# A change to a kernel

A Trainium2 kernel in raw Bass. Each change is traced through the code before it is run; then its result is given, and at the end why.

## The inputs

From the reference program:

~~~python
D_MODEL = 1024
BATCH = 1
SEQ = 512
DEPTH = 2
N_MIXERS = 2
N_GDN_LAYERS = (DEPTH + N_MIXERS - 1) // N_MIXERS
N_MLA_LAYERS = DEPTH // N_MIXERS
GDN_HEADS = 8
GDN_HEAD_DIM = 128
GDN_KEY_DIM = GDN_HEADS * GDN_HEAD_DIM
GDN_VALUE_DIM = GDN_HEADS * GDN_HEAD_DIM
GDN_CONV = 4
GDN_CHUNK = 64
GDN_IN = 2 * GDN_KEY_DIM + 2 * GDN_VALUE_DIM + 2 * GDN_HEADS
MLA_HEADS = 8
MLA_NOPE = 128
MLA_ROPE = 64
MLA_V = 128
MLA_Q_RANK = 384
MLA_KV_RANK = 256
MLA_IN = MLA_Q_RANK + MLA_KV_RANK + MLA_ROPE
ROPE_THETA = 10000.0
Q_BLOCK = 128
D_FF = ((8 * D_MODEL + 3 * 256 - 1) // (3 * 256)) * 256
N_MOD = 6
EPS = 1e-6
CHUNK = 64
MEM_LEN = 256
NEG_INF = -1e30
A_Q_HEADS = 8
A_KV_HEADS = 2
A_HEAD_DIM = 64
A_WINDOW = 128
A_WIN_CHUNKS = A_WINDOW // CHUNK
A_WIDTH = A_Q_HEADS * A_HEAD_DIM
B_HEADS = 4
B_KEY_DIM = 128
B_VAL_DIM = 128
B_WIDTH = B_HEADS * B_VAL_DIM
ROT_BASE = 10000.0
C_WIDTH = D_MODEL
C_CONV = 3
X_HEADS = 4
X_HEAD_DIM = D_MODEL // X_HEADS
ODD_IN = 4 * C_WIDTH
def setup_inputs(seed=0):
    out = dict(first_inputs(seed))
    for name, value in second_inputs(seed + 1).items():
        if name != "x":
            out[name + "_2"] = value
    return out
def setup_inputs(seed=0):
    import zlib
    import numpy as np
    out = dict(_drawn_inputs(seed))
    spreads = {}
    factors = {'gdn_norm_g': 3.212,
     'mla_q_norm_g': 8.0,
     'mla_kv_norm_g': 6.393,
     'e_norm_2': 5.453,
     'e_sink_2': 64.0,
     'o_norm_2': 17.451,
     'o_conv_b_2': 64.0,
     'c_norm_2': 8.0,
     'c_mem_norm_2': 8.0,
     'final_norm_2': 29.912}
    for name, (base, spread) in spreads.items():
        noise = np.random.default_rng([zlib.crc32(name.encode()), seed]).standard_normal(out[name].shape)
        drawn = base * np.exp(spread * noise) if base else spread * noise
        out[name] = __import__('jax').numpy.asarray(drawn.astype(out[name].dtype))
    for name, factor in factors.items():
        out[name] = (out[name] * factor).astype(out[name].dtype)
    return out
~~~

## The kernel

This version passes the check below. Parts that the changes do not touch are left out, as marked.

~~~python
from contextlib import ExitStack, contextmanager
import numpy as np
import concourse.bass as bass
from concourse import mybir
ALU = mybir.AluOpType
ACT = mybir.ActivationFunctionType
AX_X = mybir.AxisListType.X
F32 = mybir.dt.float32
F32R = mybir.dt.float32r
I32 = mybir.dt.int32
P = 128
T = 512
TT = T // P
D = 1024
KD = D // P
# ... lines 16 to 18 left out
MEM = 256
# ... lines 20 to 27 left out
def tables():
# ... lines 29 to 50 left out
    ang = (inv[:, None] * np.arange(T, dtype=f)[None, :]).astype(f).astype(np.float64)
# ... lines 52 to 61 left out
    cols = np.stack([np.tile(inv_rope, 4),
                     np.tile(np.repeat(np.array([1.0, -1.0], f), 32), 2)], 1).astype(f)
    return square, wide, cols
VEC_A = [("ada_b0", 48), ("ada_b1", 48), ("c", 8), ("conv_w0", 8), ("conv_w1", 8), ("conv_w2", 8)]
VEC_B = [("mix0", 8), ("mix1", 8), ("ffn0", 8), ("ffn1", 8), ("gdn_norm", 1), ("q_norm", 3),
# ... lines 67 to 74 left out
SLAB0, USE0 = {}, {}
_s = _u = 0
for _name, _n in PLAN:
    SLAB0[_name], USE0[_name] = _s, _u
    _s += _n
    _u += {"ab": 0, "mla": 24}.get(_name, _n)
NORM_OF = {"mix0": 0, "ffn0": 1, "mix1": 2, "ffn1": 3, "e": 4, "x0": 5, "o": 6, "x1": 7}
# ... lines 82 to 88 stand in the diff
ADA_HEAD = 8
ADA_LAYER = 6 * D // ADA_COLS
class Own:
    def __init__(self, eng, sem):
        self.eng, self.sem, self.base, self.off, self.n = eng, sem, 0, 0, 0
    def __call__(self, ins):
        ins.then_inc(self.sem, 1)
        self.n += 1
        return self.n
    def settle(self, n=None):
        self.eng.wait_ge(self.sem, self.off + self.base + (self.n if n is None else n))
# ... lines 100 to 107 stand in the diff
        self.base, self.off, self.n = outer + per * count, 0, 0
def build(nc, a, out):
    ctx = ExitStack()
    with ctx:
        def sb(name, shape, dt=F32):
            return ctx.enter_context(nc.sbuf_tensor(name, shape, dt))
        def sem(name):
            return ctx.enter_context(nc.semaphore(name))
        xT = sb("xT", [P, KD, T])
        hH, hL = sb("hH", [P, KD, T], F32R), sb("hL", [P, KD, T], F32R)
# ... lines 118 to 125 left out
        WIDE = sb("WIDE", [P, 8, T])
        adaw = [WIDE[:, 4 * n:4 * n + 4].rearrange("p a (b t) -> p (a b) t", t=ADA_COLS) for n in range(2)]
        adaacc = sb("adaacc", [P, 2, ADA_COLS])
        A = sb("A", [P, 18, T])
# ... lines 130 to 139 left out
        at, col = 0, {}
        for group, base in ((VEC_A, 0), (VEC_B, P)):
            at = base
# ... lines 143 to 146 left out
        modT = sb("modT", [P, 2 * 48])
        gainA = sb("gainA", [P, 4, KD])
        zeros8, ones8 = sb("zeros8", [P, KD]), sb("ones8", [P, KD])
# ... lines 150 to 152 left out
        bc8 = sb("bc8", [P, 3, 8])
        cw = sb("cw", [P, 24, 4])
# ... lines 155 to 158 left out
        S = sb("S", [P, 2, P])
# ... lines 160 to 162 left out
        banks = [ctx.enter_context(nc.psum_tensor(f"bank{n}", [P, T], F32)) for n in range(8)]
        acc, SS, B3, B4, B5, B6, B7 = banks[:2], banks[2], *banks[3:]
        rstd, tn = B6, (B4, B5)
        w_loaded = [sem(f"w_loaded{n}") for n in range(2)]
        w_begun = sem("w_begun")
        w_high = sem("w_high")
        w_split = sem("w_split")
        slab_done = sem("slab_done")
# ... lines 171 to 177 stand in the diff
        rstd_ready, t_ready, hh_ready, h_ready = sem("rstd_ready"), sem("t_ready"), sem("hh_ready"), sem("h_ready")
        yt_ready, yh_ready, y_ready = sem("yt_ready"), sem("yh_ready"), sem("y_ready")
        mod_ready = sem("mod_ready")
        sc_ready, nm_ready, exp_done, pn_ready = sem("sc_ready"), sem("nm_ready"), sem("exp_done"), sem("pn_ready")
        tr_ready, pt_ready, pv_done = sem("tr_ready"), sem("pt_ready"), sem("pv_done")
        sil_ready, u_ready, vec_ready, f_norm = sem("sil_ready"), sem("u_ready"), sem("vec_ready"), sem("f_norm")
        r_vt, r_qk, r_vtok, r_sc, r_scm, r_pv, r_osq, r_oss, r_ors = (
            sem(f"r_{n}") for n in ("vt", "qk", "vtok", "sc", "scm", "pv", "osq", "oss", "ors"))
        x_memt, x_memp, x_memhi, x_vp, x_vtok, x_pv = (sem(f"x_{n}") for n in ("memt", "memp", "memhi", "vp", "vtok", "pv"))
        out_done = sem("out_done")
        g = {n: sem("g_" + n) for n in (
# ... lines 189 to 191 left out
        m = {n: sem("m_" + n) for n in (
# ... lines 193 to 199 left out
        def _(sp):
            def load(s, slot, src, kc, cols=P):
                if not isinstance(s, int) or s >= 2:
                    sp.wait_ge(w_split, s - 1)
                sp.dma_start(slab_view(stage[slot], kc, cols), src).then_inc(w_loaded[slot], 16)
            def load_ada(n, slot, layer, at):
                if not isinstance(n, int) or n >= 2:
                    sp.wait_ge(ada_summed, n - 1)
                src = a["ada_w"][layer].rearrange("(k p) (n c) -> n p k c", p=P, c=ADA_COLS)
                sp.dma_start(adaw[slot], src[at]).then_inc(ada_loaded[slot], 16)
# ... lines 210 to 214 left out
            def ffn_loads(f):
                for half in range(2):
# ... lines 217 to 220 left out
                    def turn(i, ada):
                        load(s0 + i * 2, 0, gate[i + HALF * half], KD)
                        load(s0 + i * 2 + 1, 1, up[i + HALF * half], KD)
                        if ada:
                            for j in range(2):
                                n = 12 * half + i * 2 + j
                                load_ada(ADA_LAYER + n, j, 1, n)
                    if f == 0:
                        with sp.Fori(0, 6) as i:
                            turn(i, True)
                        with sp.Fori(6, HALF) as i:
                            turn(i, False)
                    else:
                        with sp.Fori(0, HALF) as i:
                            turn(i, False)
# ... lines 236 to 269 stand in the diff
                for j in range(4):
                    load(SLAB0["gdn"] + i * 4 + j, j % 2, vin[i + 8 * j], KD)
            def head_ada(i):
                for j in range(2):
                    load_ada(ADA_HEAD + i * 2 + j, j, 0, ADA_HEAD + i * 2 + j)
            head_slabs(0)
            with sp.Fori(0, 7) as i:
# ... lines 277 to 320 left out
        def _(pool):
# ... lines 322 to 339 left out
        def _(pe):
            pe.sem_inc(tr_ready, 2)
            pe.sem_inc(pv_done, 2)
            def free(b, uses):
                pe.wait_ge(taken[b], uses + 1)
# ... lines 345 to 352 left out
            def slab(s, slot, uses, xh, xl, kc=KD, n=T):
                pe.wait_ge(w_split, s + 1)
                free(slot, uses)
                product(acc[slot], slot, xh, xl, kc, n).then_inc(slab_done, 1)
            def first_pair(which, s, uses):
# ... lines 358 to 360 left out
                for k in range(KD):
                    pe.wait_ge(h_ready, KD * NORM_OF[which] + k + 1)
                    for j in range(2):
                        h, l = slab_view(wH[j], KD)[:, k, :], slab_view(wL[j], KD)[:, k, :]
                        pe.matmul(acc[j][:], h, hH[:, k, :], start=k == 0, stop=False)
                        pe.matmul(acc[j][:], h, hL[:, k, :], start=False, stop=False)
                        mm = pe.matmul(acc[j][:], l, hH[:, k, :], start=False, stop=k == KD - 1)
                        if k == KD - 1:
                            mm.then_inc(slab_done, 1)
            def turn_over(bank, tiles, width=P):
# ... lines 371 to 380 stand in the diff
                pe.wait_ge(sq_ready, 9 * r + 1)
                pe.matmul(SS[:], ones, sq[:, 1, :], start=True, stop=False).then_inc(ss_done, 1)
            def squares(slot, count, last=False):
                pe.wait_ge(sq_ready, count)
                pe.matmul(SS[:], ones, sq[:, slot, :], start=False, stop=last).then_inc(ss_done, 1)
            def norm_squares(r):
                squares_first(r)
                squares(1, 9 * r + 1)
                for k in range(KD):
                    squares(k % 2, 9 * r + k + 2, k == KD - 1)
# ... lines 391 to 401 left out
            def ffn(f, r):
                for half in range(2):
                    name = f"f{f}{half}up"
                    s0, u0 = SLAB0[name], USE0[name]
                    def turn(i, ada, first=False):
                        if first:
                            first_pair(f"ffn{f}", s0, u0 // 2)
                        else:
                            for j in range(2):
                                slab(s0 + i * 2 + j, j, u0 // 2 + i, hH, hL)
                        if ada:
                            for j in range(2):
                                ada_group(ADA_LAYER + 12 * half + i * 2 + j, j)
# ... lines 415 to 417 left out
                    if f == 0:
                        with pe.Fori(peeled, 6) as i:
                            turn(i, True)
                        with pe.Fori(6, HALF) as i:
                            turn(i, False)
                    else:
                        with pe.Fori(peeled, HALF) as i:
                            turn(i, False)
# ... lines 426 to 432 stand in the diff
            pe.wait_ge(x_in, 16)
            xtok = A[:, 0:8].rearrange("p (t a) c -> p t (a c)", t=TT)
            for k in range(KD):
# ... lines 436 to 444 stand in the diff
                for k in range(KD):
                    h, l = slab_view(wH[k // 4], 4, 16)[:, k % 4], slab_view(wL[k // 4], 4, 16)[:, k % 4]
                    o, c = B3[:, 16 * t:16 * t + 16], slice(t * P, (t + 1) * P)
                    pe.matmul(o, hH[:, k, c], h, start=k == 0, stop=False)
                    pe.matmul(o, hL[:, k, c], h, start=False, stop=False)
                    mm = pe.matmul(o, hH[:, k, c], l, start=False, stop=k == KD - 1)
            mm.then_inc(slab_done, 2)
# ... lines 452 to 454 left out
            pe.matmul(B4[:, 32:64], table("chunk_of"), gflat, start=True, stop=True).then_inc(g["gsum"], 1)
            q, k_, v, gs, E, dec, attn, LT, X, XT, ktok, wT, Pm, vn = (A[:, n] for n in range(14))
            def head_sums(i, chunks):
                for c in chunks:
# ... lines 459 to 466 left out
                    if k == KD - 1:
                        mm.then_inc(slab_done, 1)
            def head_squares(i):
                for j, bank in enumerate((B3, B4)):
                    pe.wait_ge(g["sq"], i * 2 + j + 1)
                    pe.matmul(bank[:], ones, sq[:, j, :], start=True, stop=True).then_inc(g["ss"], 1)
            def head(i, ahead):
# ... lines 474 to 486 stand in the diff
                        c = slice(t * P, (t + 1) * P)
                        mm = pe.matmul(bank[:, c], k_[:, c], rhs[:, c], start=True, stop=True)
                    mm.then_inc(g["gram"], 1)
                pe.wait_ge(g["erow"], i + 1)
                turn_over(B6, [vraw[:, t * P:(t + 1) * P] for t in range(TT)])
                turn_over(B7, [k_[:, t * P:(t + 1) * P] for t in range(TT)]).then_inc(g["wtok"], 1)
                fill(7, 9)
                pe.wait_ge(g["xt"], i * LEVELS + 1)
                turn_over(B5, [XT[:, t * P:(t + 1) * P] for t in range(TT)]).then_inc(g["xp"], 1)
# ... lines 496 to 694 left out
            def cross(r):
                base = UNIT0[f"x{r}"]
# ... lines 697 to 700 left out
                def turn(i):
                    s0, u0 = SLAB0[f"x{r}"] + i * 6, USE0[f"x{r}"] // 2 + i * 3
                    for j in range(2):
                        slab(s0 + j, j, u0, memH, memL, n=MEM)
                    for j in range(2):
                        slab(s0 + 2 + j, j, u0 + 1, memH, memL, n=MEM)
                    if isinstance(i, int):
                        first_pair(f"x{r}", s0 + 4, u0 + 2)
                    else:
                        for j in range(2):
                            slab(s0 + 4 + j, j, u0 + 2, hH, hL)
                    free(0, u0 + 3)
                    free(1, u0 + 3)
                    for t in range(2):
                        for c in range(2):
                            mm = pe.transpose(B7[:, t * MEM + c * P:t * MEM + (c + 1) * P], vtx[:, c, t * P:(t + 1) * P], ident)
                    mm.then_inc(x_vp, 1)
                    def score(u, bank):
                        for c in range(2):
                            mm = pe.matmul(bank[:, 0:MEM], qx[:, c, u * P:(u + 1) * P], kx[:, c, :], start=c == 0, stop=c == 1)
                        return mm
                    def pv(u):
                        if u < TT - 1:
                            return
                        pe.wait_ge(x_vtok, r * 4 + i + 1)
                        for c in range(2):
                            pe.wait_ge(y_ready, 24 + 16 * r + i * 2 + c - 1)
                            for b in range(2):
                                mm = pe.matmul((SS, B7)[c][:], vx[:, b, c * P:(c + 1) * P], ptx[:, b, :], start=b == 0, stop=b == 1)
                            mm.then_inc(x_pv, 1)
                    attend(base + i * TT, TT, score, [2] * TT, pv)
# ... lines 732 to 750 left out
            for k in range(KD):
# ... lines 752 to 754 left out
                turn_over((B4, B5)[k % 2], [A[:, k, t * P:(t + 1) * P] for t in range(TT)]).then_inc(turned, 1)
        @block.scalar
        def _(act):
# ... lines 758 to 760 left out
            def inv_sqrt(ready, count, out, in_, mean, times=1.0, load=True):
                if load:
                    act.preload_act_table_set(LN_EXP)
                act.wait_ge(ready, count)
# ... lines 765 to 767 left out
            def square_x(k, slot, r, count):
                act.wait_ge(ss_done, 10 * r + count + 1)
                act.activation(sq[:, slot, :], xT[:, k, :], ACT.Square).then_inc(sq_ready, 1)
            def squares_of_x(r, before):
                for k in range(KD):
                    act.wait_ge(x_ready, before + k + 1)
# ... lines 774 to 782 stand in the diff
                        act.activation(hH[:, i * 2 + j, :], tn[j][:], ACT.Identity,
                                       bias=shift[:, bass.ds(i * 2 + j, 1)]).then_inc(hh_ready, 1)
            def residual(name, r):
                u0 = USE0[name] // 2
                with act.Fori(0, KD // 2) as i:
                    for j in range(2):
                        act.wait_ge(taken[j], u0 + i + 2)
                        square_x(i * 2 + j, j, r, i * 2 + j)
            def high_y(n, chunk, src=None):
# ... lines 792 to 794 left out
                act.activation(yH[:, chunk, :], src, ACT.Copy).then_inc(yh_ready, 1)
            YT_SKIP = [0]
            def copy_sum(b, s, out, func=ACT.Copy, n=T, wait=slab_done):
                if func == ACT.Silu:
                    act.preload_act_table_set(SILU)
                act.wait_ge(wait, s + 1)
                act.activation(out, acc[b][:, 0:n], func).then_inc(taken[b], 1)
            def ffn(f, r):
                for half in range(2):
                    s0, u0 = SLAB0[f"f{f}{half}up"], USE0[f"f{f}{half}up"] // 2
                    with act.Fori(0, HALF) as i:
                        copy_sum(0, s0 + i * 2, A[:, 0], ACT.Silu)
                        act.wait_ge(taken[1], u0 + i + 2)
                        act.activation(uH[:, i, :], A[:, 1], ACT.Copy).then_inc(sil_ready, 1)
# ... lines 809 to 821 stand in the diff
            own.settle()
            act.activation(tmp8[:, 3], tmp8[:, 3], ACT.Ln, bias=1.0).then_inc(g["sp"], 1)
            act.wait_ge(g["gsum"], 1)
            gc = B4[:, 0:32].rearrange("p (t h) -> p t h", h=8)
            act.activation(tmp8[:, 0], gc, ACT.Exp).then_inc(g["gexp"], 1)
# ... lines 827 to 841 left out
            def head_rnorms(i):
                for j, (bank, times) in enumerate(((B3, P ** -0.5), (B4, 1.0))):
                    inv_sqrt(g["ss"], i * 2 + j + 1, tb[:, j, :], bank[:], 1.0, times, load=j == 0).then_inc(g["rn"], 1)
            def head(i, ahead):
# ... lines 846 to 851 left out
                act.activation(wT, B3[:], ACT.Copy, scale=-1.0).then_inc(g["wt"], 1)
                if ahead:
                    act.preload_act_table_set(SILU)
                for c in range(8):
                    rows, tile = slice(64 * (c % 2), 64 * (c % 2) + 64), slice(c // 2 * P, (c // 2 + 1) * P)
                    act.wait_ge(g["v_ps"], i * 8 + c + 1)
                    act.activation(vn[rows, tile], B4[rows, tile], ACT.Copy).then_inc(g["vn"], 1)
# ... lines 859 to 866 left out
                inv_sqrt(g["oss"], i + 1, ors, B7[:], 1.0 / P, load=not ahead).then_inc(g["ors"], 1)
# ... lines 868 to 880 left out
            head(7, False)
            residual("gdn_out", 1)
            norm("ffn0", modT[:, 24:32])
            ffn(0, 2)
            act.wait_ge(mod_ready, 2)
# ... lines 886 to 895 stand in the diff
            inv_sqrt(m["ss"], 3, tb[:, 0, :], B3[:], 1.0 / 384).then_inc(m["rs"], 1)
            inv_sqrt(m["ss"], 5, tb[:, 1, :], B4[:], 1.0 / 256, load=False).then_inc(m["rs"], 1)
            act.wait_ge(slab_done, SLAB0["mla_in"] + 6)
            for j in range(5):
                act.wait_ge(m["c"], j + 2)
                act.activation(hH[:, j, :], A[:, j], ACT.Copy).then_inc(m["chi"], 1)
            def attend(base, units, scale, widths, sink=None, pt=None):
                for u in range(units + 1):
                    if u < units:
# ... lines 905 to 907 left out
                        act.wait_ge(nm_ready, base + u + 1)
                        act.wait_ge(tr_ready, base + u + 1)
                        ins = act.activation(A[:, PROB[u % 2], 0:n], (B3, B4)[u % 2][:, 0:n], ACT.Exp, scale=scale,
                                             bias=nm[:, u % 2:u % 2 + 1], accum_out=esum[:, u % 2:u % 2 + 1])
# ... lines 912 to 914 left out
                    if u >= 1:
                        w = u - 1
                        act.wait_ge(tr_ready, base + w + 3)
                        n = widths[w] * P
                        if pt is None:
                            act.wait_ge(pv_done, base + w + 1)
                            act.activation(A[:, PT[w % 2], 0:n], (B5, B6)[w % 2][:, 0:n], ACT.Copy).then_inc(pt_ready, 1)
                        else:
                            act.activation(pt(w), (B5, B6)[w % 2][:, 0:n].rearrange("p (b c) -> p b c", c=P),
                                           ACT.Copy).then_inc(pt_ready, 1)
            qn, kn = A[:, 0:2], A[:, 3:5]
            with act.Fori(0, 4) as i:
                for n in range(2):
                    copy_sum(n, i * 5 + n, qn[:, n], wait=m["part"])
                for n in range(2):
                    copy_sum(n, i * 5 + 2 + n, kn[:, n], wait=m["part"])
                copy_sum(0, i * 5 + 4, A[:, 6], wait=m["part"])
                copy_sum(1, SLAB0["mla"] + i * 2 + 1, A[:, 7])
                base = UNIT0["mla"] + i * 8
# ... lines 934 to 955 left out
            with act.Fori(0, 4) as i:
# ... lines 957 to 960 left out
                act.activation(A[:, 14, 0:TT * 64].rearrange("p (t c) -> p t c", c=64), vtk[:, i // 2], ACT.Copy).then_inc(m["g"], 1)
# ... lines 962 to 964 left out
            def memory_rows(r):
                mtok = A[:, 8:12].rearrange("p (t a) c -> p t (a c)", t=2)
                dump = A[:, 12:14].rearrange("p a c -> p (a c)")
                act.dma_start(mtok, a["mem_2"][0].rearrange("(t p) d -> p t d", p=P)).then_inc(mem_in, 16)
                act.wait_ge(mem_in, 16 * (r + 1))
# ... lines 970 to 977 left out
            def memory_high(r):
                for n in range(4):
                    act.wait_ge(x_memp, r * 4 + n + 1)
                    for k in range(2):
                        f = 2 * n + k
                        act.activation(memH[:, f], (B3, B7)[n % 2][:, k * MEM:(k + 1) * MEM], ACT.Copy,
                                       scale=col[f"cm{r}"][:, f:f + 1]).then_inc(x_memhi, 1)
            memory_rows(0)
            with act.Fori(0, 4) as i, own.each(i, 1, 4):
# ... lines 987 to 990 left out
                act.activation(A[:, 3], B7[:], ACT.Copy).then_inc(r_vtok, 1)
                act.wait_ge(r_pv, i * 4 + 4)
                act.activation(sq[:, 0, :], B5[:], ACT.Square).then_inc(r_osq, 1)
                inv_sqrt(r_oss, i + 1, tb[:, 1, :], B6[:], 1.0 / P).then_inc(r_ors, 1)
                high_y(20 + i, 4 + i)
# ... lines 996 to 1006 stand in the diff
                           pt=lambda u: A[:, 5:7, u * P:(u + 1) * P])
# ... lines 1008 to 1013 stand in the diff
            YT_SKIP[0] = 16
            memory_rows(1)
            with act.Fori(0, 8) as i:
                s = SLAB0["o"] + i * 4
                copy_sum(0, s, A[:, 0])
                copy_sum(1, s + 1, A[:, 1])
# ... lines 1020 to 1026 left out
            for k in range(KD):
                act.wait_ge(turned, 9 + k + 1)
                act.activation(otok[:, :, k * P:(k + 1) * P], (B4, B5)[k % 2][:].rearrange("p (t c) -> p t c", c=P),
                               ACT.Copy).then_inc(turned_out, 1)
# ... lines 1031 to 1034 left out
        def _(dve):
            own = Own(dve, dve_own)
            for b in range(2):
                dve.sem_inc(taken[b], 1)
# ... lines 1039 to 1044 left out
            def ada_sum(n, half, slot, rows=range(KD)):
                if 0 in rows:
                    dve.wait_ge(ada_loaded[slot], (half + 1) * 16)
                for k in rows:
                    if k == 0:
                        ins = dve.tensor_scalar(adaacc[:, slot], adaw[slot][:, 0], cT[:, 0:1], None, ALU.mult)
                    else:
                        own.settle()
                        ins = dve.scalar_tensor_tensor(out=adaacc[:, slot], in0=adaw[slot][:, k], scalar=cT[:, k:k + 1],
                                                       in1=adaacc[:, slot], op0=ALU.mult, op1=ALU.add)
                    if k < KD - 1:
# ... lines 1056 to 1064 stand in the diff
                own(dve.scalar_tensor_tensor(out=gainA[:, n], in0=modT[:, at:at + 8], scalar=1.0, in1=gain,
                                             op0=ALU.add, op1=ALU.mult))
            def norm(which, gain, shift):
# ... lines 1068 to 1084 stand in the diff
                s0, u0 = SLAB0[name], USE0[name]
                if squares:
                    zero_squares()
                with dve.Fori(0, KD // 2) as i:
                    for j in range(2):
                        k = i * 2 + j
                        dve.wait_ge(slab_done, s0 + i * 2 + j + 1)
                        dve.scalar_tensor_tensor(out=xT[:, k, :], in0=acc[j][:], scalar=gate[:, bass.ds(k, 1)], in1=xT[:, k, :],
                                                 op0=ALU.mult, op1=ALU.add).then_inc(taken[j], 1)
            def low_y(n, chunk, src=None):
                dve.wait_ge(yh_ready, n + 1)
                dve.tensor_tensor(yL[:, chunk, :], yt[:] if src is None else src, yH[:, chunk, :].bitcast(F32),
                                  ALU.subtract).then_inc(y_ready, 1)
                dve.wait_ge(y_ready, n + 1)
            def ffn(f):
                for half in range(2):
                    s0, u0 = SLAB0[f"f{f}{half}up"], USE0[f"f{f}{half}up"] // 2
                    done = HALF * (2 * f + half)
                    def turn(i, ada):
                        n0 = ADA_LAYER + 12 * half
                        if ada:
                            for j in range(2):
                                ada_sum(n0 + i * 2 + j, n0 // 2 + i, j)
                        dve.wait_ge(taken[0], u0 + i + 2)
                        dve.wait_ge(slab_done, s0 + i * 2 + 2)
                        dve.tensor_tensor(A[:, 1], acc[1][:], A[:, 0], ALU.mult).then_inc(taken[1], 1)
                        dve.wait_ge(sil_ready, done + i + 1)
                        dve.tensor_tensor(uL[:, i, :], A[:, 1], uH[:, i, :].bitcast(F32), ALU.subtract).then_inc(u_ready, 1)
                        dve.wait_ge(u_ready, done + i + 1)
                        if ada:
                            for j in range(2):
                                own(ada_write(n0 + i * 2 + j, j, n0 + i * 2 + 2))
                    if f == 0:
                        with dve.Fori(0, 6) as i, own.each(i, 16, 6):
                            turn(i, True)
                        with dve.Fori(6, HALF) as i:
                            turn(i, False)
                    else:
                        with dve.Fori(0, HALF) as i:
                            turn(i, False)
                    residual(f"f{f}{half}down", modT[:, 48 * f + 40:48 * f + 48], half == 1)
            own(dve.memset(zeros8[:], 0.0))
# ... lines 1127 to 1145 stand in the diff
            own.settle()
            dve.tensor_tensor(tmp8[:, 2], tmp8[:, 1], tmp8[:, 2], ALU.max).then_inc(g["azb"], 1)
            dve.wait_ge(g["eb"], 1)
            own(dve.tensor_scalar(tok[:, 1], tmp8[:, 0], 1.0, None, ALU.add))
            own.settle()
            own(dve.reciprocal(tok[:, 1], tok[:, 1]))
            dve.wait_ge(g["sp"], 1)
# ... lines 1153 to 1172 left out
            def conv(i, j, taps):
                row = (q, k_, vraw)[j]
                if 3 in taps:
                    dve.wait_ge(taken[j % 2], USE0["gdn"] // 2 + i * 2 + j // 2 + 2)
# ... lines 1177 to 1245 left out
                own(dve.scalar_tensor_tensor(out=LT, in0=B6[:], scalar=col["gdn_norm"], in1=ors, op0=ALU.mult, op1=ALU.mult))
# ... lines 1247 to 1267 left out
            ang, turns = A[:, 0], A[:, 1]
# ... lines 1269 to 1281 left out
            dve.tensor_scalar(ang, ang, 3.1415925, -3.1415925, ALU.min, ALU.max).then_inc(m["ang"], 1)
# ... lines 1283 to 1285 left out
            dve.tensor_tensor(turns, turns, ang, ALU.max).then_inc(m["ang"], 1)
# ... lines 1287 to 1302 left out
            for j in range(5):
                dve.wait_ge(m["rs"], 1 if j < 3 else 2)
                gain = col["q_norm"][:, j:j + 1] if j < 3 else col["kv_norm"][:, j - 3:j - 2]
# ... lines 1306 to 1332 left out
            with dve.Fori(0, 4) as i, own.each(i, 2 + 16, 4):
# ... lines 1334 to 1337 left out
                base = UNIT0["mla"] + i * 8
# ... lines 1339 to 1346 left out
                dve.scalar_tensor_tensor(out=xT[:, k, :], in0=xT[:, k, :], scalar=col["final"][:, k:k + 1], in1=rstd[:],
                                         op0=ALU.mult, op1=ALU.mult).then_inc(x_ready, 1)
# ... lines 1349 to 1351 left out
            with dve.Fori(0, 4) as i, own.each(i, 8 * 4, 4):
                base = UNIT0["e"] + i * 8
                attend(base, 8, 64 ** -0.5, [1, 2, 2, 2] * 2, sink=lambda u: bc8[:, 2, bass.ds(i * 2 + u // TT, 1)])
                dve.wait_ge(pv_done, base + 10)
                dve.tensor_tensor(yt[:], B7[:], A[:, 7], ALU.mult).then_inc(yt_ready, 1)
                low_y(16 + i, i)
            def memory_low(r):
                for n in range(4):
                    dve.wait_ge(x_memhi, r * 8 + 2 * n + 2)
                    for k in range(2):
                        f = 2 * n + k
                        dve.scalar_tensor_tensor(out=memL[:, f], in0=(B3, B7)[n % 2][:, k * MEM:(k + 1) * MEM],
                                                 scalar=col[f"cm{r}"][:, f:f + 1], in1=memH[:, f].bitcast(F32),
                                                 op0=ALU.mult, op1=ALU.subtract).then_inc(x_memt, 1)
            with dve.Fori(0, 4) as i, own.each(i, 3, 4):
                for j in range(2):
                    u = USE0["e_b"] // 2 + i * 2
                    dve.wait_ge(slab_done, SLAB0["e_b"] + i * 4 + j + 1)
                    rotate(A[:, j], tb[:, 0, :], acc[j], WIDE[:, 2], WIDE[:, 3], 64, lambda ins: ins.then_inc(taken[j], 1))
                    own.settle()
                    dve.wait_ge(taken[j], u + 2)
                    dve.tensor_tensor(A[:, j], A[:, j], tb[:, 0, :], ALU.add).then_inc(r_qk, 1)
                    dve.wait_ge(r_qk, i * 2 + j + 1)
                for t in range(TT):
# ... lines 1376 to 1379 left out
                    dve.tensor_tensor(A[:, 5 + t % 2, 0:n], (B3, B4)[t % 2][:, 0:n], WIDE[:, 4 + i, 0:n], ALU.mult).then_inc(r_scm, 1)
                dve.wait_ge(r_ors, i + 1)
                own(dve.tensor_tensor(A[:, 7], B5[:], tb[:, 1, :], ALU.mult))
                own.settle()
                dve.tensor_tensor(yt[:], A[:, 7], A[:, 4], ALU.mult).then_inc(yt_ready, 1)
                low_y(20 + i, 4 + i)
# ... lines 1386 to 1402 stand in the diff
            own(dve.memset(pads[:, 0, 0:2], 0.0))
            own.settle()
            with dve.Fori(0, 8) as i, own.each(i, 5, 8):
                u = USE0["o"] // 2 + i * 2
                dve.wait_ge(taken[1], u + 2)
                dve.wait_ge(slab_done, SLAB0["o"] + i * 4 + 3)
                dve.tensor_tensor(pads[:, 0, 2:2 + T], acc[0][:], A[:, 1], ALU.mult).then_inc(taken[0], 1)
                dve.wait_ge(taken[0], u + 3)
# ... lines 1411 to 1419 left out
                dve.wait_ge(taken[1], u + 3)
# ... lines 1421 to 1429 left out
                dve.scalar_tensor_tensor(out=A[:, k], in0=xT[:, k, :], scalar=col["final2"][:, k:k + 1], in1=rstd[:],
                                         op0=ALU.mult, op1=ALU.mult).then_inc(f_norm, 1)
def pieces_of(x, bits=8, n=4):
    out = []
    for _ in range(n):
        scale = 2.0 ** (bits - 1 - np.floor(np.log2(x)))
        out.append(float(np.floor(x * scale) / scale))
# ... lines 1437 to 1453 stand in the diff
    }
def kernel(**inputs):
    import concourse.bacc as bacc
    from concourse.bass_utils import run_bass_kernel_spmd
    nc = bacc.Bacc("TRN2", target_bir_lowering=False, num_devices=1)
# ... lines 1459 to 1468 left out
~~~

## The check

Each version is built for the chip and then run in the instruction-level simulator with its race detector on. The run must end, and the outputs must be finite and agree with the reference within bounds. A version can fail by a data race, a semaphore race, a deadlock, NaN or inf, wrong values, a read of memory that it has not written, or a refusal by the build. The simulator fills memory that was never written with NaN and refuses most reads of bytes that still belong to an earlier tile. The race detector takes semaphore waits and drains, with what follows from them, as order. Queue order serves between TensorE's matmuls and transposes, except in the row-tile case below; on another engine it does not order a compute instruction's write after an earlier compute instruction's read, whatever the distance. It also counts as data races, when nothing orders them, two engines on one PSUM bank and 32-partition quadrant, reads included; two matmuls from different row tiles of one tiling mode into one bank and quadrant; and two Pool instructions in which different Q7 cores both read or both write the same 16 partitions, the cores being counted from each operand's start partition. A wait on an engine's compute instruction covers its earlier compute instructions. Most reads of SBUF or PSUM bytes last written under another tensor's name are refused, padding included.

## Change 1, to the kernel above

~~~diff
--- before.py
+++ after.py
@@ -82,7 +82,6 @@
 RUN_OF = {"mix0": 0, "ffn0": 1, "mix1": 2, "ffn1": 3, "e": 5, "x0": 6, "o": 7, "x1": 8}
 UNIT0 = {"mla": 0, "e": 32, "x0": 64, "x1": 80}
 PROB, PT = (8, 9), (10, 11)
-VEC_LOADS = len(VEC_A) + len(VEC_B) + 4
 VEC_ROWS = P + sum(n for _, n in VEC_B)
 TWO_PI = 2 * np.pi
 ADA_COLS = 256
@@ -100,8 +99,9 @@
     def now(self):
         return self.off + self.base + self.n
     @contextmanager
-    def each(self, i, per, count):
-        outer, self.base = self.base + self.n, self.base + self.n
+    def each(self, i, per, count, start=0):
+        outer = self.base + self.n
+        self.base = outer - start * per
         self.n, self.off = 0, i * per
         yield
         assert self.n == per, (self.n, per)
@@ -171,7 +171,8 @@
         taken = [sem(f"taken{n}") for n in range(2)]
         ada_loaded = [sem(f"ada_loaded{n}") for n in range(2)]
         ada_summed, ada_cols = sem("ada_summed"), sem("ada_cols")
-        small_in, x_in, vec_in, wide_in, mem_in = (sem(n) for n in ("small_in", "x_in", "vec_in", "wide_in", "mem_in"))
+        small_in, x_in, vec_in, par_in, wide_in, mem_in = (
+            sem(n) for n in ("small_in", "x_in", "vec_in", "par_in", "wide_in", "mem_in"))
         turned, turned_out = sem("turned"), sem("turned_out")
         act_own, dve_own, pe_own = sem("act_own"), sem("dve_own"), sem("pe_own")
         x_ready, sq_ready, ss_done = sem("x_ready"), sem("sq_ready"), sem("ss_done")
@@ -236,34 +237,20 @@
                     residual_loads(f"f{f}{half}down", a["ffn_w_down"][f][HALF * P * half:HALF * P * (half + 1), :], HALF)
             sp.dma_start(tab[:], a["square"]).then_inc(small_in, 16)
             sp.dma_start(cols2[:], a["cols"]).then_inc(small_in, 16)
-            vecs = {"c": a["c"][0], "gdn_norm": a["gdn_norm_g"][0], "q_norm": a["mla_q_norm_g"][0],
-                    "kv_norm": a["mla_kv_norm_g"][0], "final": a["final_norm_g"], "e_norm": a["e_norm_2"][0],
-                    "o_norm": a["o_norm_2"][0], "final2": a["final_norm_2"], "conv_b": a["o_conv_b_2"][0]}
-            for n in range(2):
-                vecs |= {f"ada_b{n}": a["ada_b"][n], f"mix{n}": a["norm_mix_g"][n], f"ffn{n}": a["norm_ffn_g"][n],
-                         f"cn{n}": a["c_norm_2"][n], f"cm{n}": a["c_mem_norm_2"][n]}
-            for n in range(3):
-                vecs[f"conv_w{n}"] = a["o_conv_w_2"][0][n]
-            rowtiles = [A[:, 16, 0:P], A[:, 17, 0:P]]
-            loads = 0
-            for tile, group in zip(rowtiles, (VEC_A, VEC_B)):
-                at = 0
-                for name, n in group:
-                    sp.dma_start(tile[at:at + n, :], vecs[name].rearrange("(n c) -> n c", c=P)).then_inc(vec_in, 16)
-                    at += n
-                    loads += 1
-            assert loads == len(VEC_A) + len(VEC_B)
-            sp.dma_start(bc8[:, 0, :], a["gdn_a_log"].broadcast_to((P, 8))).then_inc(vec_in, 16)
-            sp.dma_start(bc8[:, 1, :], a["gdn_dt_bias"].broadcast_to((P, 8))).then_inc(vec_in, 16)
-            sp.dma_start(bc8[:, 2, :], a["e_sink_2"].broadcast_to((P, 8))).then_inc(vec_in, 16)
-            sp.dma_start(cw[:], a["gdn_conv_w"][0].rearrange("(n p) c -> p n c", p=P)).then_inc(vec_in, 16)
+            sp.dma_start(A[:, 16, 0:P], a["vectors"][0:P, :]).then_inc(vec_in, 16)
+            sp.dma_start(A[0:VEC_ROWS - P, 17, 0:P], a["vectors"][P:VEC_ROWS, :]).then_inc(vec_in, 16)
             sp.dma_start(A[:, 0:8].rearrange("p (t a) c -> p t (a c)", t=TT),
                          a["x"][0].rearrange("(t p) d -> p t d", p=P)).then_inc(x_in, 16)
-            for n in range(ADA_HEAD):
-                if n == 2:
-                    win = a["gdn_w_in"][0]
-                    for j in range(2):
-                        load(j, j, win[512 * j:512 * (j + 1), 4 * D:4 * D + 16].rearrange("(k p) c -> p k c", p=P), 4, 16)
+            for n in range(2):
+                load_ada(n, n, 0, n)
+            sp.dma_start(bc8[:, 0, :], a["gdn_a_log"].broadcast_to((P, 8))).then_inc(par_in, 16)
+            sp.dma_start(bc8[:, 1, :], a["gdn_dt_bias"].broadcast_to((P, 8))).then_inc(par_in, 16)
+            sp.dma_start(bc8[:, 2, :], a["e_sink_2"].broadcast_to((P, 8))).then_inc(par_in, 16)
+            sp.dma_start(cw[:], a["gdn_conv_w"][0].rearrange("(n p) c -> p n c", p=P)).then_inc(par_in, 16)
+            win = a["gdn_w_in"][0]
+            for j in range(2):
+                load(j, j, win[512 * j:512 * (j + 1), 4 * D:4 * D + 16].rearrange("(k p) c -> p k c", p=P), 4, 16)
+            for n in range(2, ADA_HEAD):
                 load_ada(n, n % 2, 0, n)
             vin = by_cols(win[:, 0:4 * D])
             def head_slabs(i):
@@ -371,10 +358,10 @@
                 for n, tile in enumerate(tiles):
                     mm = pe.transpose(bank[:, n * width:(n + 1) * width], tile, ident)
                 return mm
-            def ada_group(n, slot):
+            def ada_group(n, slot, bank=SS):
                 pe.wait_ge(ada_summed, n + 1)
                 for c in range(2):
-                    mm = pe.matmul(SS[:, 2 * slot + c:2 * slot + c + 1], adaacc[:, slot, c * P:(c + 1) * P],
+                    mm = pe.matmul(bank[:, 2 * slot + c:2 * slot + c + 1], adaacc[:, slot, c * P:(c + 1) * P],
                                    ones[:, 0:1], start=True, stop=True)
                 mm.then_inc(ada_cols, 1)
             def squares_first(r):
@@ -426,7 +413,7 @@
                     pe.wait_ge(u_ready, HALF * (2 * f + half + 1))
                     residual(f"f{f}{half}down", uH, uL, HALF, r if half else None)
             pe.wait_ge(small_in, 32)
-            pe.wait_ge(vec_in, 16 * VEC_LOADS)
+            pe.wait_ge(vec_in, 32)
             pe.transpose(B3[:, 0:P], A[:, 16, 0:P], ident)
             rows = VEC_ROWS - P
             pe.transpose(B3[:, P:VEC_ROWS], A[0:rows, 17, 0:P], ident[0:rows, 0:rows]).then_inc(turned, 1)
@@ -436,9 +423,9 @@
                 if k >= 2:
                     pe.wait_ge(x_ready, k - 1)
                 turn_over((B4, B5)[k % 2], [xtok[:, t, k * P:(k + 1) * P] for t in range(TT)]).then_inc(turned, 1)
+            norm_squares(0)
             for n in range(ADA_HEAD):
-                ada_group(n, n % 2)
-            norm_squares(0)
+                ada_group(n, n % 2, B7)
             pe.wait_ge(h_ready, 8)
             pe.wait_ge(w_split, 2)
             for t in range(TT):
@@ -474,13 +461,14 @@
                 def fill(*chunks):
                     if ahead:
                         head_sums(i + 1, range(*chunks))
+                fill(0, 5)
                 pe.wait_ge(g["head"], i + 1)
                 for t in range(TT):
                     pe.matmul(B6[:, t * P:(t + 1) * P], hs[:, 4, t:t + 1].broadcast_to((P, P)), table("upto"), start=True, stop=True)
                 for t in range(TT):
                     mm = pe.matmul(B5[:, t * P:(t + 1) * P], hs[:, 1, t:t + 1].broadcast_to((P, P)), ident, start=True, stop=True)
                 mm.then_inc(g["rows"], 1)
-                fill(0, 7)
+                fill(5, 7)
                 pe.wait_ge(g["kb"], i + 1)
                 for bank, rhs in ((B3, Pm), (B4, q)):
                     for t in range(TT):
@@ -774,9 +762,10 @@
                     square_x(k, k % 2, r, k)
             def rstd_of(r):
                 inv_sqrt(ss_done, 10 * r + 10, rstd[:], SS[:], 1.0 / D).then_inc(rstd_ready, 1)
-            def norm(which, shift):
+            def norm(which, shift, have_rstd=False):
                 n = NORM_OF[which]
-                rstd_of(RUN_OF[which])
+                if not have_rstd:
+                    rstd_of(RUN_OF[which])
                 with act.Fori(0, KD // 2) as i:
                     for j in range(2):
                         act.wait_ge(t_ready, 8 * n + i * 2 + j + 1)
@@ -809,13 +798,16 @@
                 residual(f"f{f}1down", r)
             act.wait_ge(vec_ready, 1)
             act.activation(cT[:], col["c"], ACT.Silu).then_inc(m["c"], 1)
+            for k in range(KD):
+                act.wait_ge(turned, k + 2)
+                act.activation(xT[:, k, :], (B4, B5)[k % 2][:], ACT.Copy).then_inc(x_ready, 1)
             squares_of_x(0, 0)
             norm("mix0", modT[:, 0:8])
             act.preload_act_table_set(LN_EXP)
             ab = B3[:, 0:64].rearrange("p (t h) -> p t h", h=16)
             act.wait_ge(g["azb"], 1)
             act.activation(tmp8[:, 0], ab[:, :, 8:16], ACT.Exp, scale=-1.0).then_inc(g["eb"], 1)
-            act.wait_ge(vec_ready, 1)
+            act.wait_ge(par_in, 64)
             own(act.activation(bc8[:, 0, :], bc8[:, 0, :], ACT.Exp))
             act.wait_ge(g["azb"], 1)
             own(act.activation(tmp8[:, 3], tmp8[:, 2], ACT.Exp, scale=-1.0))
@@ -886,10 +878,11 @@
             norm("mix1", modT[:, 48:56])
             act.dma_start(A[:, 11].bitcast(I32), a["positions"].broadcast_to((P, T))).then_inc(wide_in, 16)
             act.dma_start(WIDE[:, 2:8], a["wide"].rearrange("p (a c) -> p a c", c=T)).then_inc(wide_in, 16)
-            act.wait_ge(m["ang"], 2)
-            act.activation(WIDE[:, 1], A[:, 0], ACT.Sin).then_inc(m["sin"], 1)
-            act.activation(WIDE[:, 0], A[:, 1], ACT.Sin, scale=-1.0, bias=float(np.pi / 2)).then_inc(m["sin"], 1)
             for j in range(5):
+                if j == 3:
+                    act.wait_ge(m["ang"], 2)
+                    act.activation(WIDE[:, 1], A[:, 0], ACT.Sin).then_inc(m["sin"], 1)
+                    act.activation(WIDE[:, 0], A[:, 1], ACT.Sin, scale=-1.0, bias=float(np.pi / 2)).then_inc(m["sin"], 1)
                 copy_sum(j % 2, SLAB0["mla_in"] + j, A[:, 12 + j])
                 act.wait_ge(taken[j % 2], (USE0["mla_in"] + j) // 2 + 2)
                 act.activation(A[:, 6 + j], A[:, 12 + j], ACT.Square).then_inc(m["sq"], 1)
@@ -996,11 +989,16 @@
             memory_high(0)
             residual("e_out", 6)
             def cross(r, run):
-                norm(f"x{r}", zeros8)
-                with act.Fori(0, 4) as i:
+                def keys(i):
+                    for c in range(2):
+                        copy_sum(c, SLAB0[f"x{r}"] + i * 6 + c, A[:, 2, c * MEM:(c + 1) * MEM], n=MEM)
+                rstd_of(RUN_OF[f"x{r}"])
+                keys(0)
+                norm(f"x{r}", zeros8, have_rstd=True)
+                def turn(i):
                     s = SLAB0[f"x{r}"] + i * 6
-                    for c in range(2):
-                        copy_sum(c, s + c, A[:, 2, c * MEM:(c + 1) * MEM], n=MEM)
+                    if not isinstance(i, int):
+                        keys(i)
                     for c in range(2):
                         copy_sum(c, s + 4 + c, A[:, c])
                     attend(UNIT0[f"x{r}"] + i * TT, TT, MEM ** -0.5, [2] * TT,
@@ -1008,6 +1006,9 @@
                     for c in range(2):
                         act.wait_ge(x_pv, r * 8 + i * 2 + c + 1)
                         high_y(0, i * 2 + c, (SS, B7)[c][:])
+                turn(0)
+                with act.Fori(1, 4) as i:
+                    turn(i)
                 residual(f"x{r}_out", run)
             cross(0, 7)
             norm("o", zeros8)
@@ -1056,9 +1057,9 @@
                         own(ins)
                     else:
                         ins.then_inc(ada_summed, 1)
-            def ada_write(n, slot, groups):
+            def ada_write(n, slot, groups, bank=SS):
                 dve.wait_ge(ada_cols, groups)
-                return dve.tensor_tensor(modT[:, bass.ds(n * 2, 2)], SS[:, 2 * slot:2 * slot + 2],
+                return dve.tensor_tensor(modT[:, bass.ds(n * 2, 2)], bank[:, 2 * slot:2 * slot + 2],
                                          vec[:, bass.ds(n * 2, 2)], ALU.add)
             def gain_of(n, gain, at):
                 own.settle()
@@ -1068,17 +1069,23 @@
                 n = NORM_OF[which]
                 own.settle()
                 dve.wait_ge(rstd_ready, RUN_OF[which] + 1)
-                with dve.Fori(0, KD // 2) as i:
+                def product_of(k, j):
+                    dve.scalar_tensor_tensor(out=tn[j][:], in0=xT[:, k, :], scalar=gain[:, bass.ds(k, 1)], in1=rstd[:],
+                                             op0=ALU.mult, op1=ALU.mult).then_inc(t_ready, 1)
+                def low(k, j):
+                    dve.wait_ge(hh_ready, 8 * n + k + 1)
+                    dve.scalar_tensor_tensor(out=hL[:, k, :], in0=tn[j][:], scalar=shift[:, bass.ds(k, 1)],
+                                             in1=hH[:, k, :].bitcast(F32), op0=ALU.add, op1=ALU.subtract).then_inc(h_ready, 1)
+                for j in range(2):
+                    product_of(j, j)
+                with dve.Fori(0, KD // 2 - 1) as i:
                     for j in range(2):
-                        k = i * 2 + j
-                        dve.scalar_tensor_tensor(out=tn[j][:], in0=xT[:, k, :], scalar=gain[:, bass.ds(k, 1)], in1=rstd[:],
-                                                 op0=ALU.mult, op1=ALU.mult).then_inc(t_ready, 1)
-                    for j in range(2):
-                        k = i * 2 + j
-                        dve.wait_ge(hh_ready, 8 * n + i * 2 + j + 1)
-                        dve.scalar_tensor_tensor(out=hL[:, k, :], in0=tn[j][:], scalar=shift[:, bass.ds(k, 1)],
-                                                 in1=hH[:, k, :].bitcast(F32), op0=ALU.add, op1=ALU.subtract).then_inc(h_ready, 1)
-                    dve.wait_ge(h_ready, 8 * n + i * 2 + 2)
+                        low(i * 2 + j, j)
+                        dve.wait_ge(h_ready, 8 * n + i * 2 + j + 1)
+                        product_of(i * 2 + 2 + j, j)
+                for j in range(2):
+                    low(KD - 2 + j, j)
+                dve.wait_ge(h_ready, 8 * n + KD)
             def zero_squares():
                 dve.memset(sq[:, 1, :], 0.0).then_inc(sq_ready, 1)
             def residual(name, gate, squares=True):
@@ -1127,19 +1134,20 @@
             own(dve.memset(ones8[:], 1.0))
             dve.wait_ge(turned, 1)
             dve.tensor_copy(vec[:, 0:VEC_ROWS], B3[:, 0:VEC_ROWS]).then_inc(vec_ready, 1)
-            for k in range(KD):
-                dve.wait_ge(turned, k + 2)
-                dve.tensor_copy(xT[:, k, :], (B4, B5)[k % 2][:]).then_inc(x_ready, 1)
+            zero_squares()
             dve.wait_ge(m["c"], 1)
             dve.wait_ge(vec_ready, 1)
             for n in range(ADA_HEAD):
                 ada_sum(n, n // 2, n % 2)
-                own(ada_write(n, n % 2, n + 1))
+                if n:
+                    own(ada_write(n - 1, (n - 1) % 2, n, B7))
+            own(ada_write(ADA_HEAD - 1, (ADA_HEAD - 1) % 2, ADA_HEAD, B7))
             gain_of(0, col["mix0"], 8)
-            zero_squares()
+            dve.wait_ge(x_ready, KD)
             norm("mix0", gainA[:, 0], modT[:, 0:8])
             ab = B3[:, 0:64].rearrange("p (t h) -> p t h", h=16)
             dve.wait_ge(slab_done, 2)
+            dve.wait_ge(par_in, 64)
             own(dve.tensor_tensor(tmp8[:, 1], ab[:, :, 0:8], bc8[:, 1, :].unsqueeze(1).broadcast_to((P, TT, 8)), ALU.add))
             own.settle()
             own(dve.tensor_scalar(tmp8[:, 2], tmp8[:, 1], -1.0, None, ALU.mult))
@@ -1386,17 +1394,23 @@
             memory_low(0)
             residual("e_out", ones8)
             def cross(r):
+                def values(i):
+                    for c in range(2):
+                        dve.wait_ge(slab_done, SLAB0[f"x{r}"] + i * 6 + 3 + c)
+                        dve.tensor_copy(A[:, 4, c * MEM:(c + 1) * MEM], acc[c][:, 0:MEM]).then_inc(taken[c], 1)
+                values(0)
                 norm(f"x{r}", col[f"cn{r}"], zeros8)
-                with dve.Fori(0, 4) as i, own.each(i, 8, 4):
-                    s = SLAB0[f"x{r}"] + i * 6
-                    for c in range(2):
-                        dve.wait_ge(slab_done, s + 3 + c)
-                        dve.tensor_copy(A[:, 4, c * MEM:(c + 1) * MEM], acc[c][:, 0:MEM]).then_inc(taken[c], 1)
+                def turn(i):
+                    if not isinstance(i, int):
+                        values(i)
                     dve.wait_ge(x_vp, r * 4 + i + 1)
                     dve.tensor_copy(A[:, 3], B7[:]).then_inc(x_vtok, 1)
                     attend(UNIT0[f"x{r}"] + i * TT, TT, MEM ** -0.5, [2] * TT)
                     for c in range(2):
                         low_y(24 + 16 * r + i * 2 + c, i * 2 + c, (SS, B7)[c][:])
+                turn(0)
+                with dve.Fori(1, 4) as i, own.each(i, 8, 3, 1):
+                    turn(i)
                 residual(f"x{r}_out", ones8)
             cross(0)
             norm("o", col["o_norm"], zeros8)
@@ -1437,17 +1451,26 @@
         x -= out[-1]
     return out + [float(np.float32(x))]
 INPUTS = [
-    "x", "c", "positions", "ada_w", "ada_b", "norm_mix_g", "norm_ffn_g", "gdn_w_in", "gdn_conv_w", "gdn_a_log",
-    "gdn_dt_bias", "gdn_norm_g", "gdn_w_out", "mla_w_in", "mla_q_norm_g", "mla_kv_norm_g", "mla_w_uq", "mla_w_ukv",
-    "mla_w_out", "ffn_w_gate", "ffn_w_up", "ffn_w_down", "final_norm_g", "mem_2", "e_norm_2", "e_w_in_2", "e_sink_2",
-    "e_w_out_2", "o_norm_2", "o_w_in_2", "o_conv_w_2", "o_conv_b_2", "o_w_out_2", "c_norm_2", "c_mem_norm_2",
-    "c_wq_2", "c_wkv_2", "c_wo_2", "final_norm_2",
+    "x", "positions", "ada_w", "gdn_w_in", "gdn_conv_w", "gdn_a_log",
+    "gdn_dt_bias", "gdn_w_out", "mla_w_in", "mla_w_uq", "mla_w_ukv",
+    "mla_w_out", "ffn_w_gate", "ffn_w_up", "ffn_w_down", "mem_2", "e_w_in_2", "e_sink_2",
+    "e_w_out_2", "o_w_in_2", "o_w_out_2",
+    "c_wq_2", "c_wkv_2", "c_wo_2",
 ]
 def laid_out(inputs):
     uq = np.asarray(inputs["mla_w_uq"]).reshape(384, 4, 2, 192)
     ukv = np.asarray(inputs["mla_w_ukv"]).reshape(256, 4, 2, 2, P)
     rope = np.asarray(inputs["mla_w_in"])[0][:, 5 * P:]
+    vecs = {"c": inputs["c"][0], "gdn_norm": inputs["gdn_norm_g"][0], "q_norm": inputs["mla_q_norm_g"][0],
+            "kv_norm": inputs["mla_kv_norm_g"][0], "final": inputs["final_norm_g"], "e_norm": inputs["e_norm_2"][0],
+            "o_norm": inputs["o_norm_2"][0], "final2": inputs["final_norm_2"], "conv_b": inputs["o_conv_b_2"][0]}
+    for n in range(2):
+        vecs |= {f"ada_b{n}": inputs["ada_b"][n], f"mix{n}": inputs["norm_mix_g"][n], f"ffn{n}": inputs["norm_ffn_g"][n],
+                 f"cn{n}": inputs["c_norm_2"][n], f"cm{n}": inputs["c_mem_norm_2"][n]}
+    for n in range(3):
+        vecs[f"conv_w{n}"] = inputs["o_conv_w_2"][0][n]
     return {
+        "vectors": np.concatenate([np.asarray(vecs[name]).reshape(-1, P) for name, _ in VEC_A + VEC_B], 0),
         "mla_w_rope": np.concatenate([rope, rope], 1),
         "mla_w_uq": np.concatenate([uq[..., :P].reshape(384, 4, 2 * P), uq[..., P:].reshape(384, 4, P)], 2).reshape(384, -1),
         "mla_w_ukv": np.ascontiguousarray(ukv.transpose(0, 1, 3, 2, 4)).reshape(256, -1),
~~~

### Trace

1. The hunks, in order.
- `VEC_LOADS` is removed.
- `Own.each` gains `start`.
- New semaphore `par_in`.
- SP: two loads of `a["vectors"]` into `A[:,16]` and `A[:,17]` on `vec_in`. `bc8` and `cw` move to `par_in`. ada slabs 0 and 1 go first.
- PE `ada_group` takes a bank.
- PE waits `vec_in` 32.
- PE runs `norm_squares(0)` before the head ada groups, which go to B7.
- PE `head`: `fill(0, 5)` moves above the `g["head"]` wait.
- ACT `norm` gains `have_rstd`.
- ACT takes over the B4/B5 to `xT` copies on `x_ready`.
- ACT waits `par_in` 64.
- The ACT Sin pair moves to j == 3.
- ACT `cross`: `rstd_of`, `keys(0)`, then `norm`, with turn 0 peeled (two hunks).
- DVE `ada_write` takes a bank.
- DVE `norm` is pipelined over `tn` = (B4, B5).
- DVE start: `zero_squares` earlier, `ada_write` one step late on B7, wait `x_ready` 8.
- DVE waits `par_in` 64.
- DVE `cross`: `values(0)` before `norm`, turn 0 peeled.
- Host side builds `vectors`.

2. Counts. `VEC_A` has 48+48+8+8+8+8 = 128 rows, matching `[0:P]`. Two DMAs give `vec_in` = 32, four give `par_in` = 64, and every printed wait is for the full total. The Trainium skill (DMA: Bandwidth & Descriptors) warns that partial counts on a shared semaphore prove nothing; none is printed. `cw` is read on DVE after DVE's `par_in` wait. `bc8[:, 2]` is read later still on DVE. The declaration of `a["vectors"]` is in lines left out.

3. `Own.each(i, 8, 3, 1)`: base = outer − 8 and off = 8i. At i = 1 the sum is outer, at i = 3 it is outer + 16. The exit sets outer + 24. Turn 0 adds its 8 to `n` before `outer` is taken, so the total is 32, as before.

4. ACT `xT` copies. Copy k waits `turned` k+2; PE rewrites the bank at k after `x_ready` k−1, the copy of k−2. `squares_of_x` waits `x_ready` k+1 before reading `xT`. `zero_squares` gives `sq_ready` 1. `square_x(0)` waits `ss_done` 1, `square_x(1)` overwrites `sq[:,1]` after `ss_done` 2, the second read of the zeros. No cycle: PE's transposes need only ACT's copies, which need only `turned`. DVE's later writes to B4/B5 follow `x_ready` 8.

5. Delayed `ada_write` on B7: does DVE read B7 while PE writes it? DVE order: `ada_sum(0)`, `ada_sum(1)`, `ada_write(0)`, `ada_sum(2)`, `ada_write(1)`, and so on.
- `ada_sum(1)` ends with `ins.then_inc(ada_summed, 1)`, giving 2.
- PE `ada_group(1, 1, B7)` waits only `ada_summed` ≥ 2, then writes `B7[:, 2:3]` and `B7[:, 3:4]` on all 128 partitions.
- DVE `ada_write(0, 0, 1, B7)` waits `ada_cols` ≥ 1, met by group 0, and reads `B7[:, 0:2]` on all 128 partitions.
- DVE has not waited for `ada_cols` 2, so group 1 is not ordered before the read.
- PE's group 1 waits on an increment from a DVE instruction that precedes the read, so the read is not ordered before group 1.

In the old order `ada_write(n)` stood before `ada_sum(n+1)`, and the `ada_summed` wait of group n+1 covered it. The in-loop ffn form waits `n0 + i * 2 + 2`, both groups of the pair. The new form has neither cover. The Trainium skill (PSUM — Partial Sum Buffer) states that two engines on one bank and quadrant collide even at disjoint columns, and the check counts this as a data race. The pair recurs for n = 2..7: `ada_write(n−1)` against group n. Only the last, `ada_write(7, 1, 8)`, is ordered. The lines of `ada_sum` are printed in full apart from the increments in the diff context, and they hold no `ada_cols` wait.

6. A second question in the same loop: `adaacc[:, 0]` is rewritten by `ada_sum(2)` after `ada_write(0)` waited `ada_cols` 1, which covers group 0's read. At n = 7, slot 1 was read by group 5, covered by `ada_write(5)` waiting 6. Group 2 overwrites `B7[:, 0:2]` after `ada_summed` 3, which follows `ada_write(0)` on DVE and is covered by the wait. These close. `rstd_of(0)` reads SS and writes B6, neither of which is B7.

7. Pipelined DVE `norm`. `product_of(0,0)` and `(1,1)` give `t_ready` 8n+1 and 8n+2. At i = 0, j = 0: `low(0,0)` waits `hh_ready` 8n+1, so ACT has finished reading B4. `h_ready` 8n+1 then orders `product_of(2,0)` after DVE's own read. ACT's read of B5 for k = 1 can overlap, on a different bank, and it does not touch B6. At i = 2 the products are k = 6 and 7. The tail runs `low(6)` and `low(7)`. Increments stay in k order, 8 each, and the bank is k % 2 as ACT expects.

8. `cross`: is there a cycle? With s0 and u0 from PE `turn(0)`:
- Slabs s0 and s0+1 need `taken` u0+1, given by the DVE residual. ACT `keys(0)` waits `slab_done` s0+1 and s0+2, then raises `taken` to u0+2.
- Slabs s0+2 and s0+3 follow; DVE `values(0)` waits s0+3 and s0+4, then enters `norm`.
- ACT ran `rstd_of` before `keys(0)`, so `rstd_ready` is already raised.
- `first_pair` then waits `h_ready`.

None of these slabs needs `hH`, so the chain ends. The position of PE's last squares relative to `turn(0)` is in lines left out. `A[:, 2]` and `A[:, 4]` were last read before the output residual's slabs, which the `slab_done` waits cover.

9. Sin at j == 3: the `m["sin"]` count is unchanged and the operands are disjoint from `A[:, 12+j]` and `A[:, 6+j]`. The DVE producer of `m["ang"]` is partly left out. `fill(0, 5)` writes `acc` for head i+1; its waits are left out, and both pieces stay in TensorE order.

10. Weighing. Steps 2 to 4 and 6 to 8 close on printed lines; step 9 rests partly on lines left out. Step 5 finds an unordered pair on every schedule: DVE's read of `B7[:, 0:2]` in `ada_write(0, 0, 1, B7)` and PE's writes of `ada_group(1, 1, B7)`, on one bank and all quadrants. It lies in the opening phase, before the head loop or `cross` is reached, so it should be met first. The forecast is a data race by PSUM bank conflict on B7.

Verdict before the run: it fails with a data race (chance of passing: 6 in 100).

### Result

The version failed with a data race.

~~~text
PsumBankConflict: PSUM bank conflict (core 0): DVE READ(bank7) and the earlier PE WRITE(bank7) both use PSUM bank 7, partitions 0-31, and nothing orders them: the earlier instruction is PE instruction #48 and engine DVE is only synchronized with PE instructions through #46.
Prior Instruction I-1750 :  PE Matmult out=[dt.float32@bank7_set+3:[[512, 128], [1, 1]]] in=[dt.float32@tab_set+128:[[2048, 128], [1, 1]], dt.float32@adaacc_set+384:[[512, 128], [1, 128]]] start_tensor_calc=True stop_tensor_calc=True tile_size=(128, 128) tile_position=(0, 0)  update:S[ada_cols]++1
Current Instruction I-7718 : DVE TensorTensor wait:S[ada_cols]>=1 out=[dt.float32@modT_set:[[96, 128], [1, 2]]] in=[dt.float32@bank7_set:[[512, 128], [1, 2]], dt.float32@vec_set:[[256, 128], [1, 2]]] op=AluOpType.add  update:S[dve_own]++1
~~~

## Trying a fix

Step 5 found it: the DVE read is `ada_write(0, 0, 1, B7)`, waiting `ada_cols` >= 1, and the PE write at bank7+3 is `ada_group(1, 1, B7)`. A repair can part neighbouring groups while keeping the late write; alternating B7 and B3 does so.

~~~diff
--- before.py
+++ after.py
@@ -426,5 +426,5 @@
             norm_squares(0)
             for n in range(ADA_HEAD):
-                ada_group(n, n % 2, B7)
+                ada_group(n, n % 2, (B7, B3)[n % 2])
             pe.wait_ge(h_ready, 8)
             pe.wait_ge(w_split, 2)
@@ -1141,6 +1141,6 @@
                 ada_sum(n, n // 2, n % 2)
                 if n:
-                    own(ada_write(n - 1, (n - 1) % 2, n, B7))
-            own(ada_write(ADA_HEAD - 1, (ADA_HEAD - 1) % 2, ADA_HEAD, B7))
+                    own(ada_write(n - 1, (n - 1) % 2, n, (B7, B3)[(n - 1) % 2]))
+            own(ada_write(ADA_HEAD - 1, (ADA_HEAD - 1) % 2, ADA_HEAD, (B7, B3)[(ADA_HEAD - 1) % 2]))
             gain_of(0, col["mix0"], 8)
             dve.wait_ge(x_ready, KD)
~~~

Group n+1 now writes the other bank while group n is read, and group n+2 waits for `ada_sum(n+2)`, which follows `ada_write(n)` on DVE. B3's copy into `vec` precedes every `ada_summed` increment, and the `ab` products wait for `h_ready` 8. No count changes. The remaining risk is a hidden fault in the earlier `fill(0, 5)`, the peeled `cross` or the pipelined `norm`, parts of which rest on left-out lines. Chance of passing: 77 in 100.

The patched version passed the check.

The pass bears out the trace of the patch: neighbouring groups now use different banks, and group n+2, which reuses the bank of group n, waits for an increment that follows `ada_write(n)` on DVE. The message is gone and no second fault showed, though the patched version was not run on a chip. The patch cures the fault. It keeps the one-step delay and the overlap, and gives up only B3 as an idle bank there. No other printed place needs mending: the `ffn` calls wait for both groups. The other hunks passed together and were not tested alone.

## Why change 1 failed

The deciding rule comes from the check and from the Trainium skill (PSUM — Partial Sum Buffer): two engines on one bank and quadrant need an order between them, even at disjoint columns.

In the earlier kernel `ada_write(n)` preceded `ada_sum(n+1)`, so group n+1's `ada_summed` wait covered the read.

A chip would be harmed whenever the two accesses overlap: the skill page reports `PSUM_COLLISION`, status 1004, and that colliding readers mostly get some wrong data, in a smaller share of the elements for a small read (not run).

The trace in hindsight. Step 5 decided it, and its finding holds.

Step 4 is false in "ACT's copies, which need only `turned`". They also stand behind `act.wait_ge(vec_ready, 1)`, which DVE raises after `turned` 1, so there is still no cycle. The same sentence omits that PE's transposes also wait on `small_in` 32, `vec_in` 32 and `x_in` 16, loads that stand ahead of the ada and slab loads on SP.

Step 8 (place of PE's last squares, last reads of `A[:, 2]` and `A[:, 4]`) and step 9 (`m["ang"]`, the waits of `fill(0, 5)`) rested on left-out lines. The patched version keeps that code unchanged and passed, so those doubts close for the simulator only. Step 10 is false in saying that steps 2 and 8 close on printed lines: step 2 itself leaves the declaration of `a["vectors"]` to left-out lines, the read of `cw` is not printed, and step 8 rests on left-out lines as above.

To carry over. When a PSUM read is delayed by one step so that the next matmul group can start, check that the next group writes another bank or quadrant, or that a wait orders the two; disjoint columns of one bank do not separate two engines.
